# A change to a kernel

A Trainium2 kernel in Tile for eight cores. Each change is traced through the code before it is run; then its result is given, and at the end why.

## The inputs

From the reference program:

~~~python
D_MODEL = 1024
BATCH = 1
SEQ = 512
DEPTH = 2
HEAD_DIM = 64
N_HEADS = D_MODEL // HEAD_DIM
MOBA_HEADS = N_HEADS // 4
DIL_HEADS = N_HEADS - MOBA_HEADS
SB_HEAD_DIM = 128
SB_HEADS = D_MODEL // SB_HEAD_DIM
MOBA_BLOCK = 256
MOBA_TOPK = 3
DILATED_PAIRS = ((128, 1), (512, 4), (2048, 16))
Q_BLOCK = 128
SB_GROUP_BLOCKS = 8
SB_CUM = 64
FFN_DIM = ((8 * D_MODEL // 3 + 127) // 128) * 128
CONV_WIDTH = 3
ROPE_THETA = 10000.0
LN_EPS = 1e-5
N_EVEN = (DEPTH + 1) // 2
N_ODD = DEPTH // 2
DEEPNORM_ALPHA = (2 * DEPTH) ** 0.25
DEEPNORM_BETA = (8 * DEPTH) ** -0.25
kernel_name = "hybrid_moba_dilated_stickbreak_convffn"
_drawn_inputs = setup_float32
def setup_float32(seed: int = 0) -> dict:
    key = jax.random.key(0)
    ks = jax.random.split(key, 20)
    D, F = D_MODEL, FFN_DIM
    sd = D ** -0.5
    def qkv_weight(k0, n):
        a, b, c = jax.random.split(k0, 3)
        wq = jax.random.normal(a, (n, D, D), jnp.float32) * sd
        wk = jax.random.normal(b, (n, D, D), jnp.float32) * sd
        wv = jax.random.normal(c, (n, D, D), jnp.float32) * sd * DEEPNORM_BETA
        return jnp.concatenate([wq, wk, wv], axis=-1)
    return {
        "x": jax.random.normal(ks[0], (BATCH, SEQ, D), jnp.float32),
        "w_qkv_ab": qkv_weight(ks[1], N_EVEN),
        "w_o_ab": jax.random.normal(ks[2], (N_EVEN, D, D), jnp.float32) * sd * DEEPNORM_BETA,
        "w_qkv_c": qkv_weight(ks[3], N_ODD),
        "w_o_c": jax.random.normal(ks[4], (N_ODD, D, D), jnp.float32) * sd * DEEPNORM_BETA,
        "ln_mix_g": 1.0 + 0.02 * jax.random.normal(ks[5], (DEPTH, D), jnp.float32),
        "ln_mix_b": 0.02 * jax.random.normal(ks[6], (DEPTH, D), jnp.float32),
        "w_up": jax.random.normal(ks[7], (DEPTH, D, 2 * F), jnp.float32) * sd * DEEPNORM_BETA,
        "conv_w": jax.random.normal(ks[8], (DEPTH, CONV_WIDTH, 2 * F), jnp.float32) * CONV_WIDTH ** -0.5,
        "conv_b": 0.01 * jax.random.normal(ks[9], (DEPTH, 2 * F), jnp.float32),
        "w_down": jax.random.normal(ks[10], (DEPTH, F, D), jnp.float32) * F ** -0.5 * DEEPNORM_BETA,
        "ln_ffn_g": 1.0 + 0.02 * jax.random.normal(ks[11], (DEPTH, D), jnp.float32),
        "ln_ffn_b": 0.02 * jax.random.normal(ks[12], (DEPTH, D), jnp.float32),
    }
def setup_float32(seed=0):
    import zlib
    import numpy as np
    out = dict(_drawn_inputs(seed))
    spreads = {}
    factors = {'conv_b': 29.443}
    for name, (base, spread) in spreads.items():
        noise = np.random.default_rng([zlib.crc32(name.encode()), seed]).standard_normal(out[name].shape)
        drawn = base * np.exp(spread * noise) if base else spread * noise
        out[name] = __import__('jax').numpy.asarray(drawn.astype(out[name].dtype))
    for name, factor in factors.items():
        out[name] = (out[name] * factor).astype(out[name].dtype)
    return out
def setup_inputs():
    return {k: jnp.asarray(v).astype(jnp.bfloat16) for k, v in setup_float32(0).items()}
~~~

## The kernel

This version passes the check below. Parts that the changes do not touch are left out, as marked.

~~~python
import numpy as np
import ml_dtypes
from concourse import mybir, bass
import concourse.tile as tile
BF = mybir.dt.bfloat16
F32 = mybir.dt.float32
ACT = mybir.ActivationFunctionType
ALU = mybir.AluOpType
AX = mybir.AxisListType
G8 = [list(range(8))]
S, D, F = 512, 1024, 2816
FS = F // 8
ALPHA = float((2 * 2) ** 0.25)
EPS = 1e-5
NEG = -1.0e30
def input_shard_spec():
    return {}
def _tables():
    bf = ml_dtypes.bfloat16
    ident = np.eye(128, dtype=np.float32)
    rot = np.zeros((128, 128), np.float32)
    for h in range(2):
# ... lines 23 to 42 left out
    c = np.tile(np.cos(ang), (4, 1)).astype(np.float32)
    s = np.tile(np.sin(ang), (4, 1)).astype(np.float32)
    rope = np.stack([c, s], 1)
    return cst, masks, rope
def kernel(tc, ins, outs):
# ... lines 48 to 55 left out
    NOSYNC = mybir.DependencyInfo(mybir.DependencyClass.NoSync, mybir.DependencyReason.DATA)
    SYNC = mybir.DependencyInfo(mybir.DependencyClass.Sync, mybir.DependencyReason.DATA)
    with contextlib.ExitStack() as es:
        cp = es.enter_context(tc.sbuf_pool(name="const", bufs=1))
        wp = es.enter_context(tc.sbuf_pool(name="weights", bufs=1))
        ap = es.enter_context(tc.sbuf_pool(name="acts", bufs=1))
        w2p = es.enter_context(tc.sbuf_pool(name="work", bufs=2))
        w3p = es.enter_context(tc.sbuf_pool(name="work3", bufs=3))
        psu = [es.enter_context(tc.psum_pool(name=f"psu{h}", bufs=3)) for h in range(2)]
        pso = [es.enter_context(tc.psum_pool(name=f"pso{h}", bufs=1)) for h in range(2)]
        def psum_u(name, h, shape=(128, 512), dt=F32):
            return psu[h].tile(list(shape), dt, name=name, tag=f"u{h}")
        cst = cp.tile([128, 6, 128], BF, name="cst")
        xall = ap.tile([128, 2, 8 * 512], BF, name="xall", tag="xall")
        xn = xall[:, 0, :].rearrange("p (t d) -> p t d", t=4)
        xo = ap.tile([64, D], BF, name="xo")
        mask = cp.tile([128, 2, 512], BF, name="mask")
        rope = cp.tile([128, 2, 512], F32, name="rope")
# ... lines 74 to 76 left out
        pid = nc.sync.partition_id()
        wqkv, wo, wup, wdn = [None] * 2, [None] * 2, [None] * 2, [None] * 2
        def dma(after=None, **kw):
            d = nc.sync.dma_start(**kw)
            if after is not None:
                tc.add_manual_dep(d.ins, after.ins.name, SYNC, reason="load gate")
            return d
        def load_wqkv(l, after=None):
            src = ins["w_qkv_ab"] if l == 0 else ins["w_qkv_c"]
            w = wp.tile([128, 8, 3, 128], BF, name=f"wqkv{l}")
            for j in range(3):
                dma(after, out=w[:, :, j, :],
                    in_=src[0, :, bass.ds(pid * 128 + j * D, 128)].rearrange("(c p) n -> p c n", p=128))
            wqkv[l] = w
        def load_wo(l, after=None):
            src = ins["w_o_ab"] if l == 0 else ins["w_o_c"]
            w = wp.tile([128, 8, D], BF, name=f"wo{l}", tag=f"wo{l}")
            for h in range(4):
                dma(after, out=w[:, 2 * h:2 * h + 2, :],
                    in_=src[0, 256 * h:256 * h + 256, :].rearrange("(c p) n -> p c n", p=128))
            wo[l] = w
        def load_wup(l, j, after=None):
            if j == 0:
                wup[l] = wp.tile([128, 8, 2, FS], BF, name=f"wup{l}")
            dma(after, out=wup[l][:, :, j, :],
                in_=ins["w_up"][l, :, bass.ds(pid * FS + j * F, FS)].rearrange("(c p) n -> p c n", p=128))
        def load_wdn(l, after=None):
            w = wp.tile([128, 3, D], BF, name=f"wdn{l}")
            dma(after, out=w[:, 0:2, :], in_=ins["w_down"][l, bass.ds(pid * FS, 256), :].rearrange("(j p) d -> p j d", p=128))
            dma(after, out=w[0:96, 2, :], in_=ins["w_down"][l, bass.ds(pid * FS + 256, 96), :])
            wdn[l] = w
        pid_s = nc.gpsimd.partition_id()
        gbrow = cp.tile([2, D], BF, name="gbrow")
        nc.gpsimd.dma_start(out=gbrow[0:1, :], in_=ins["ln_ffn_g"][1:2, :])
        nc.gpsimd.dma_start(out=gbrow[1:2, :], in_=ins["ln_ffn_b"][1:2, :])
        prow = cp.tile([8, D], BF, name="prow")
        for i, n in enumerate(["ln_mix_g", "ln_mix_b", "ln_ffn_g", "ln_ffn_b"]):
            nc.gpsimd.dma_start(out=prow[2 * i:2 * i + 2, :], in_=ins[n][:, :])
        crow = cp.tile([16, FS], BF, name="crow")
        for j in range(2):
            nc.gpsimd.dma_start(out=crow[6 * j:6 * j + 6, :],
                in_=ins["conv_w"][:, :, bass.ds(pid_s * FS + j * F, FS)].rearrange("l j f -> (l j) f"))
            nc.gpsimd.dma_start(out=crow[12 + 2 * j:14 + 2 * j, :], in_=ins["conv_b"][:, bass.ds(pid_s * FS + j * F, FS)])
        load_wqkv(0)
        dma(out=rope[:], in_=rope_d[:, :, :])
        dma(out=mask[:], in_=mask_d[bass.ds(pid, 1), :, :, :].rearrange("o p a b -> (o p) a b"))
        for h in range(2):
            dma(out=xo[32 * h:32 * h + 32, :], in_=x_in[0, bass.ds(pid * 32 + 256 * h, 32), :])
        load_wo(0)
        load_wup(0, 0)
        load_wup(0, 1)
        dma(out=cst[:, 2:6, :], in_=cst_d[:, 2:6, :])
        ident = cst[:, 0, :]
        rot = cst[:, 1, :]
        tri = cst[:, 2, :]
        mones = cst[:, 3, :]
        strict = cst[:, 4, :]
        mean_w = cst[:, 5, :]
        one_t = cp.tile([128, 1], F32, name="one_t")
        lna_t = cp.tile([128, 1], F32, name="lna_t")
        nc.vector.memset(lna_t[:], float(np.log(ALPHA)))
        nc.vector.memset(one_t[:], 1.0)
        warm = cp.tile([128, 512], BF, name="warm")
        nc.vector.memset(warm[:], 0.0)
        vpad = ap.tile([128, 4, 4, 64], BF, name="vpad")
        nc.gpsimd.memset(vpad[:], 0.0)
        qpad = ap.tile([128, 2, 512], BF, name="qpad")
        nc.gpsimd.memset(qpad[:], 0.0)
        def warmup(n, name):
            ps = psum_u(f"warm_{name}", 0)
            for _ in range(n):
                nc.tensor.matmul(ps[:], lhsT=warm[:, 0:128], rhs=warm[:], start=True, stop=True)
        tab = {"pre": None, "name": None, "used": []}
        def table(name):
            if tab["name"] == name:
                return
            pre = nc.scalar.preload_act_table_set(name)
            for u in tab["used"]:
                tc.add_manual_dep(pre.ins, u.name, NOSYNC, reason="act table")
            tab.update(pre=pre, name=name, used=[])
        def act(o, i, func, **kw):
            table("silu_and_others" if func == ACT.Silu else "natural_log_exp_and_others")
            a_ = nc.scalar.activation(o, i, func, **kw)
            tc.add_manual_dep(a_.ins, tab["pre"].ins.name, NOSYNC, reason="act table")
            tab["used"].append(a_.ins)
            return a_
# ... lines 163 to 165 left out
        for c in range(8):
            pt = psum_u(f"xt{c}", c % 2, dt=BF)
            for t in range(4):
                nc.tensor.transpose(pt[:, t * 128:(t + 1) * 128], xn[:, t, c * 128:(c + 1) * 128], ident)
            if c % 2 == 0:
                nc.vector.tensor_copy(xT[:, c, :], pt[:])
            else:
                nc.scalar.copy(xT[:, c, :], pt[:])
        par = cp.tile([128, 8, 8], F32, name="par")
        cpm = cp.tile([128, 3, 16], F32, name="cpm")
        parb = cp.tile([128, 8, 8], BF, name="parb")
        gb = cp.tile([128, 8, 8, 32], BF, name="gb")
        ab = {i: cp.tile([128, 8, 32], F32, name=f"ab{i}") for i in (2, 3, 6)}
        ub = [ap.tile([128, 2, 514], BF, name=f"ub{c}") for c in range(3)]
        for c in range(3):
            nc.gpsimd.memset(ub[c][:, :, 0:2], 0.0)
        res0 = [ap.tile([128, 8, 32], F32, name=f"res0{h}") for h in range(2)]
        def setup_params():
            pt = psum_u("xo_t", 0, dt=BF)
            for c in range(8):
                nc.tensor.transpose(pt[:, c * 64:(c + 1) * 64], xo[:, c * 128:(c + 1) * 128], cst[0:64, 0, 0:64])
# ... lines 187 to 192 left out
            for c in range(3):
                n = 128 if c < 2 else 96
                nc.tensor.transpose(pp[0:n, 64 + c * 16:80 + c * 16], crow[:, c * 128:c * 128 + n], cst[0:16, 0, 0:16])
            nc.vector.tensor_copy(par[:].rearrange("p a b -> p (a b)"), pp[:, 0:64])
# ... lines 197 to 199 left out
            for i in range(8):
                nc.gpsimd.tensor_copy(gb[:, i, :, :], par[:, :, i:i + 1].broadcast_to([128, 8, 32]))
        def alpha_rows(i):
            nc.gpsimd.tensor_scalar(ab[i][:], par[:, :, i:i + 1].broadcast_to([128, 8, 32]), ALPHA, None, op0=ALU.mult)
        dgt = {}
        def conv_diags(l):
            c, n = 2, 96
            for j in range(2):
                for i in range(3):
                    d = cp.tile([128, 128], BF, name=f"dt{l}{j}{i}")
                    nc.vector.tensor_scalar(d[0:n, 0:n], ident[0:n, 0:n], cpm[0:n, c, 6 * j + 3 * l + i:6 * j + 3 * l + i + 1],
                                            None, op0=ALU.mult)
                    dgt[l, c, j, i] = d
        wrows = {}
        def weight_rows(name, w, gi, tiles):
            width = tiles[-1][1] + tiles[-1][2]
            t = cp.tile([2, width], BF, name=f"wr_{name}")
# ... lines 217 to 223 left out
            cols = w2p.tile([128, 16], BF, name=f"wcs_{name}", tag="wcs")
# ... lines 225 to 238 left out
        UPT = [((j, slice(c * 128, min(c * 128 + 128, FS))), j * FS + c * 128, 128 if c < 2 else 96)
               for j in range(2) for c in range(3)]
        QKT = [((j,), j * 128, 128) for j in range(3)]
        def exchange(dst, src, st, **pat):
            with tc.collective(replica_groups=G8, shared_outs=[dst], sems=1, stream=st) as cc:
                (r,) = cc.sems
                inc = cc.remote_dma_broadcast_einops(dst, src, remote_sem=r, **pat)
                cc.wait_inc(r, inc, acquire=[dst])
                return cc.last_trigger
        def a2a(dst, src, st):
            return exchange(dst, src, st, rearrange="R p S f -> S p R f")
        def allgather(dst, src, st):
            return exchange(dst, src, st, repeat="R p f -> S p R f")
        STR = ["sa", "sb"]
        STT = ["ta", "tb"]
        def stats(tag, yb, m_ps):
            sq = w2p.tile([128, 256], BF, name=f"sq_{tag}", tag="ln_sq")
# ... lines 256 to 261 left out
            nm = w2p.tile([128, 32], F32, name=f"nm_{tag}", tag="ln_nm")
            v = w2p.tile([128, 32], F32, name=f"v_{tag}", tag="ln_v")
            nc.vector.tensor_scalar(nm[:], st[:, 0:32], -1.0, None, op0=ALU.mult)
            nc.scalar.activation(v[:], st[:, 0:32], ACT.Square)
            nc.vector.tensor_tensor(v[:], st[:, 32:64], v[:], op=ALU.subtract)
            nc.vector.tensor_scalar(v[:], v[:], 0.0, EPS, op0=ALU.max, op1=ALU.add)
            act(v[:], v[:], ACT.Ln)
            return nm, v
        def norm_send(tag, h, m_ps, rx, gi, bi, last=False):
            yb = w2p.tile([128, 256], BF, name=f"yb_{tag}", tag="ln_yb")
            yg = w2p.tile([128, 256], BF, name=f"yg_{tag}", tag="ln_yg")
            xg = w2p.tile([128, 8, 8, 32], BF, name=f"xg_{tag}", tag="xg")
            rxf = rx[:].rearrange("p a b -> p (a b)")
            with tc.high_priority(offset=300):
                nc.vector.tensor_tensor(yb[:], rxf, m_ps[:, 0:256], op=ALU.add)
                yg_op = nc.vector.tensor_tensor(yg[:], yb[:], gb[:, gi, :, :].rearrange("p a b -> p (a b)"), op=ALU.mult)
            trig = allgather(xg[:].rearrange("p r c t -> p r (c t)"), yg[:], STR[h])
            yf = None
            if not last:
                yf = w2p.tile([128, 8, 32], F32, name=f"yf_{tag}", tag="ln_yf")
                with tc.issue_after(yg_op.ins):
                    nc.vector.tensor_tensor(yf[:].rearrange("p a b -> p (a b)"), rxf, m_ps[:, 0:256], op=ALU.add)
            return dict(tag=tag, h=h, m_ps=m_ps, gi=gi, bi=bi, yb=yb, yf=yf, xg=xg, trig=trig)
        def norm_stats(n):
            tag, h = n["tag"], n["h"]
            sg = w2p.tile([128, 8, 48], F32, name=f"sg_{tag}", tag="lsg")
            msg = w2p.tile([128, 48], F32, name=f"msg_{tag}", tag="msg")
            with tc.high_priority(offset=300):
                nm, v = stats(tag, n["yb"], n["m_ps"])
                act(msg[:, 0:32], v[:], ACT.Exp, scale=-0.5)
                act(msg[:, 32:48].bitcast(BF), v[:], ACT.Exp, scale=0.5)
                nc.vector.tensor_copy(msg[0:1, 32:48].bitcast(BF), nm[0:1, :])
            n["trig"] = allgather(sg[:], msg[:], STT[h])
            if n["yf"] is not None:
                ars = w2p.tile([128, 32], F32, name=f"ars_{tag}", tag="ln_ars")
                act(ars[:], v[:], ACT.Exp, scale=-0.5, bias=lna_t[:])
                n.update(nm=nm, ars=ars)
            return n["xg"], sg
        def residual(n, after):
            tag, h, yf = n["tag"], n["h"], n["yf"]
            rn = w2p.tile([128, 8, 32], F32, name=f"rn_{tag}", tag=f"ln_rn{h}")
            bc = [128, 8, 32]
            with tc.issue_after(after.ins):
                nc.gpsimd.tensor_tensor(yf[:], yf[:], n["nm"][:].unsqueeze(1).broadcast_to(bc), op=ALU.add)
                nc.gpsimd.tensor_tensor(yf[:], yf[:], n["ars"][:].unsqueeze(1).broadcast_to(bc), op=ALU.mult)
                nc.gpsimd.tensor_tensor(yf[:], yf[:], gb[:, n["gi"], :, :], op=ALU.mult)
                nc.gpsimd.tensor_tensor(rn[:], yf[:], ab[n["bi"]][:], op=ALU.add)
            return rn
        def rstd_of(sg, n=128):
            return sg[0:n, :, 0:32]
        def out_proj(l, h, o_ps, res):
            oT = w2p.tile([128, 256], BF, name=f"oT{l}{h}", tag="oT")
            nc.vector.tensor_copy(oT[:, 0:128], o_ps[:, 0:128])
            nc.scalar.copy(oT[:, 128:256], o_ps[:, 128:256])
            oA = w2p.tile([128, 8, 32], BF, name=f"oA{l}{h}", tag="oA")
            trig = a2a(oA[:], oT[:].rearrange("p (s f) -> p s f", s=8), STR[h])
            return oA, trig
        def out_mm(l, h, oA):
            m_ps = pso[h].tile([128, 512], F32, name=f"m{l}{h}", tag="o")
            for c in range(8):
                for r in range(8):
                    nc.tensor.matmul(m_ps[:, c * 32:(c + 1) * 32], lhsT=wo[l][:, r, c * 128:(c + 1) * 128], rhs=oA[:, r, :],
                                     start=(r == 0), stop=(r == 7))
            return m_ps
        def keep_warm(ps, n):
            for _ in range(n):
                nc.tensor.matmul(ps[:, 0:128], lhsT=warm[:, 0:128], rhs=warm[:, 0:128], start=True, stop=True,
                                 skip_group_check=True)
        ups = {}
        def up_mm(l, h, c, xs, js=(0, 1)):
            n = 128 if c < 2 else 96
            if 0 in js:
                if c == 0:
                    ups[l, h, "hT"] = w2p.tile([128, 3, 256], BF, name=f"hT{l}{h}", tag="hT")
                if (l, h, c) not in ups:
                    ups[l, h, c] = psum_u(f"up{l}{h}_{c}", h)
            ps = ups[l, h, c]
            for j in js:
                for k in range(8):
                    nc.tensor.matmul(ps[0:n, j * 256:(j + 1) * 256], lhsT=wup[l][:, k, j, c * 128:c * 128 + n],
                                     rhs=xs["xg"][:, :, k, :], start=(j == 0 and k == 0), stop=False, skip_group_check=True)
        def conv_taps(l, c, j):
            n = 128 if c < 2 else 96
            i = 6 * j + 3 * l
            return [cpm[0:n, c, i + t:i + t + 1] for t in range(3)], cpm[0:n, c, 12 + 2 * j + l:13 + 2 * j + l]
        def up_norm(l, h, c, sg):
            n = 128 if c < 2 else 96
            ps = ups[l, h, c]
            u = ub[c]
            for j in range(2):
                nc.tensor.matmul(ps[0:n, j * 256:(j + 1) * 256],
                                 lhsT=wrows[f"up{l}"][:, j * FS + c * 128:j * FS + c * 128 + n],
                                 rhs=sg[0:2, :, 32:48].bitcast(BF), start=False, stop=True, skip_group_check=True)
            nc.vector.tensor_tensor(u[0:n, :, 2 + 256 * h:258 + 256 * h].rearrange("p j (r t) -> p j r t", r=8),
                                    ps[0:n, :].rearrange("p (j r t) -> p j r t", j=2, r=8),
                                    rstd_of(sg, n).unsqueeze(1).broadcast_to([n, 2, 8, 32]), op=ALU.mult)
        def conv_vec(l, h, c):
            n = 128 if c < 2 else 96
            cvs = []
            for j in range(2):
                (w0, w1, w2), b = conv_taps(l, c, j)
                us = [ub[c][0:n, j, 256 * h + i:256 * h + i + 256] for i in range(3)]
                t = w3p.tile([128, 256], F32, name=f"ct{l}{h}{c}{j}", tag="ct")
                nc.scalar.activation(t[0:n, :], us[2], ACT.Identity, scale=w2, bias=b)
                nc.vector.scalar_tensor_tensor(t[0:n, :], us[1], w1, t[0:n, :], op0=ALU.mult, op1=ALU.add)
                if j == 0:
                    nc.vector.scalar_tensor_tensor(t[0:n, :], us[0], w0, t[0:n, :], op0=ALU.mult, op1=ALU.add)
                else:
                    o = w3p.tile([128, 256], BF, name=f"cv{l}{h}{c}", tag="cc")
                    nc.vector.scalar_tensor_tensor(o[0:n, :], us[0], w0, t[0:n, :], op0=ALU.mult, op1=ALU.add)
                    t = o
                cvs.append(t)
            ups[l, h, c, "cv"] = cvs
        def conv_silu(l, h, c):
            n = 128 if c < 2 else 96
            cvs = ups[l, h, c, "cv"]
            g = w3p.tile([128, 256], BF, name=f"sg{l}{h}_{c}", tag="sg")
            act(g[0:n, :], cvs[0][0:n, :], ACT.Silu)
            nc.vector.tensor_tensor(ups[l, h, "hT"][0:n, c, :], cvs[1][0:n, :], g[0:n, :], op=ALU.mult)
        def conv_pe(l, h, c):
            n = 128 if c < 2 else 96
            ps = ups[l, h, c]
            cvs = []
            for j in range(2):
                o = ps[0:n, j * 256:(j + 1) * 256]
                for i in range(3):
                    nc.tensor.matmul(o, lhsT=dgt[l, c, j, i][0:n, 0:n], rhs=ub[c][0:n, j, 256 * h + i:256 * h + i + 256],
                                     start=(i == 0), stop=(i == 2))
                cvs.append(o)
            g = w3p.tile([128, 256], BF, name=f"sg{l}{h}_{c}", tag="sg")
            act(g[0:n, :], cvs[0], ACT.Silu, bias=conv_taps(l, c, 0)[1])
            nc.vector.scalar_tensor_tensor(ups[l, h, "hT"][0:n, c, :], cvs[1], conv_taps(l, c, 1)[1], g[0:n, :],
                                           op0=ALU.add, op1=ALU.mult)
        def ffn_down(l, h):
            hT = ups[l, h, "hT"]
            sb = w2p.tile([128, 8, 8, 32], BF, name=f"sb{l}{h}", tag="sb")
            rb = w2p.tile([128, 8, 8, 32], BF, name=f"rb{l}{h}", tag="rb")
            for c2 in range(4):
                if c2 == 2:
                    yield None
                ps = psum_u(f"dn{l}{h}_{c2}", h)
                for ci in range(2):
                    c = 2 * c2 + ci
                    for j in range(3):
                        n = 128 if j < 2 else 96
                        nc.tensor.matmul(ps[:, ci * 256:(ci + 1) * 256], lhsT=wdn[l][0:n, j, c * 128:(c + 1) * 128],
                                         rhs=hT[0:n, j, :], start=(j == 0), stop=(j == 2))
                with tc.high_priority(offset=300):
                    src = ps[:].rearrange("p (c s t) -> p s c t", c=2, s=8)
                    if c2 % 2 == 0:
                        nc.scalar.copy(sb[:, :, 2 * c2:2 * c2 + 2, :], src)
                    else:
                        nc.vector.tensor_copy(sb[:, :, 2 * c2:2 * c2 + 2, :], src)
            trig = a2a(rb[:].rearrange("p r c t -> p r (c t)"), sb[:].rearrange("p s c t -> p s (c t)"), STR[h])
            yield rb, trig
        def ffn_reduce(l, h, rb):
            m_ps = pso[h].tile([128, 512], F32, name=f"f{l}{h}", tag="o")
            for r in range(8):
                nc.tensor.matmul(m_ps[:, 0:256], lhsT=ident, rhs=rb[:, r, :, :].rearrange("p c t -> p (c t)"),
                                 start=(r == 0), stop=(r == 7))
            return m_ps
        def proj0(j):
            ps = psum_u(f"qk{j}", j)
            for k in range(8):
                nc.tensor.matmul(ps[:], lhsT=wqkv[0][:, k, j, :], rhs=xT[:, k, :], start=(k == 0), stop=(k == 7))
            c1 = w2p.tile([128, 512], BF, name=f"rc{j}", tag="spt")
            s1 = w2p.tile([128, 512], BF, name=f"rs{j}", tag="a")
            nc.vector.tensor_tensor(c1[:], ps[:], rope[:, 0, :], op=ALU.mult)
            nc.vector.tensor_tensor(s1[:], ps[:], rope[:, 1, :], op=ALU.mult)
            return c1, s1
        def rope_mm(j, cs):
            p2 = psum_u(f"rp{j}", j)
            nc.tensor.matmul(p2[:], lhsT=ident, rhs=cs[0][:], start=True, stop=False)
            nc.tensor.matmul(p2[:], lhsT=rot, rhs=cs[1][:], start=False, stop=True)
            return p2
        kT = ap.tile([128, 512], BF, name="kT")
# ... lines 438 to 450 left out
        nmx = cp.tile([128, 8], F32, name="nmx")
        sm = cp.tile([128, 8], F32, name="sm")
        rs = cp.tile([128, 8], F32, name="rsm")
        def attn0(hf):
            o_ps = pso[hf].tile([128, 512], F32, name=f"oT0_{hf}", tag="o")
            qts = (0, 1) if hf == 0 else (2, 3)
            Ps, dgs = {}, {}
            for h in range(2):
                for qt in qts:
                    W = (qt + 1) * 128
# ... lines 461 to 468 left out
                    P = ap.tile([128, 512], BF, name=f"P{h}{qt}", tag=f"P{h}{qt}")
                    act(P[:, 0:W], s_ps[:, 0:W], ACT.Exp, bias=nmx[:, i:i + 1], accum_out=sm[:, i:i + 1])
                    nc.vector.reciprocal(rs[:, i:i + 1], sm[:, i:i + 1])
                    dg = ap.tile([128, 128], BF, name=f"dg{h}{qt}")
# ... lines 473 to 475 left out
        def attn0_pv(hf, st_):
# ... lines 477 to 479 left out
            def pv():
                h, kb, o0, PT = late.pop(0)
                nc.tensor.matmul(o_ps[:, o0:256], lhsT=vpad[:, kb, 2 * h:2 * h + 2, :].rearrange("p a b -> p (a b)"),
                                 rhs=PT[:, o0:256], start=(h == 0 and kb == 0), stop=(h == 1 and kb == nk - 1),
                                 skip_group_check=True)
            for h in range(2):
                for kb in range(nk):
# ... lines 487 to 492 left out
                    PT = w3p.tile([128, 256], BF, name=f"PT{hf}{h}{kb}", tag="cc")
# ... lines 494 to 512 left out
        m_a = out_mm(0, 0, oAa)
        na = norm_send("m00", 0, m_a, res0[0], 0, 2)
        rows0 = weight_rows("up0", wup[0], 0, UPT)
        next(rows0)
        xa = norm_stats(na)
        m_b = out_mm(0, 1, oAb)
        nb = norm_send("m01", 1, m_b, res0[1], 0, 2)
        conv_diags(0)
        def ffn(l, na, xa, mid1, mid2):
            mid1()
            nb, xb = mid2()
            conv_silu(l, 0, 0)
            up_norm(l, 0, 1, xa[1])
            conv_vec(l, 0, 1)
            conv_silu(l, 0, 1)
            up_mm(l, 0, 2, na)
            up_norm(l, 0, 2, xa[1])
            up_mm(l, 1, 0, nb)
            conv_pe(l, 0, 2)
            up_norm(l, 1, 0, xb[1])
            conv_vec(l, 1, 0)
            conv_silu(l, 1, 0)
            up_mm(l, 1, 1, nb)
            up_norm(l, 1, 1, xb[1])
            conv_vec(l, 1, 1)
            conv_silu(l, 1, 1)
            dn = ffn_down(l, 0)
            next(dn)
            pa, ta = next(dn)
            up_mm(l, 1, 2, nb)
            up_norm(l, 1, 2, xb[1])
            return pa, ta
        box = {}
        def mid1_0():
            up_mm(0, 0, 0, na, (0,))
            next(rows0)
            box["xb"] = norm_stats(nb)
            up_mm(0, 0, 0, na, (1,))
            next(rows0)
            box["ra"] = residual(na, nb["trig"])
            box["rb"] = residual(nb, nb["trig"])
            load_wdn(0, after=nb["trig"])
            load_wqkv(1, after=nb["trig"])
            load_wo(1, after=nb["trig"])
            load_wup(1, 0, after=nb["trig"])
            up_norm(0, 0, 0, xa[1])
            conv_vec(0, 0, 0)
            up_mm(0, 0, 1, na)
        pa, trig_pa = ffn(0, na, xa, mid1_0, lambda: (nb, box["xb"]))
        load_wup(1, 1, after=trig_pa)
# ... lines 563 to 565 left out
        m_a = ffn_reduce(0, 0, pa)
        alpha_rows(6)
        na = norm_send("f00", 0, m_a, box["ra"], 4, 6)
        dn = ffn_down(0, 1)
        next(dn)
        xa = norm_stats(na)
        pb, trig_pb = next(dn)
        next(rowsq)
        qT1 = ap.tile([128, 512], BF, name="qT1", tag="P00")
        kT1 = ap.tile([128, 512], BF, name="kT1", tag="P10")
        v1 = ap.tile([128, 4, 128], BF, name="v1", tag="P01")
        vT1 = ap.tile([128, 512], BF, name="vT1", tag="P11")
        def qkv1_mm(h, xg, j, ps=None):
            if ps is None:
                ps = psum_u(f"qkv1_{h}{j}", h)
            for k in range(8):
                nc.tensor.matmul(ps[:, 0:256], lhsT=wqkv[1][:, k, j, :], rhs=xg[:, :, k, :], start=(k == 0), stop=False)
            return ps
        def qkv1_norm(h, ps3, sg):
            cs = slice(256 * h, 256 * h + 256)
            for j in (2, 0, 1):
                ps = ps3[j]
                nc.tensor.matmul(ps[:, 0:256], lhsT=wrows["qkv"][:, j * 128:(j + 1) * 128], rhs=sg[0:2, :, 32:48].bitcast(BF),
                                 start=False, stop=True)
                dst = (qT1, kT1, vT1)[j][:, cs].rearrange("p (r t) -> p r t", r=8)
                src = ps[:, 0:256].rearrange("p (r t) -> p r t", r=8)
                if j == 0:
                    nc.vector.scalar_tensor_tensor(dst, src, float(128 ** -0.5), rstd_of(sg), op0=ALU.mult, op1=ALU.mult)
                else:
                    nc.vector.tensor_tensor(dst, src, rstd_of(sg), op=ALU.mult)
        def v1_transpose(h):
            pv1 = psum_u(f"v1p{h}", h, dt=BF)
            for t in range(2):
                nc.tensor.transpose(pv1[:, t * 128:(t + 1) * 128], vT1[:, (2 * h + t) * 128:(2 * h + t + 1) * 128], ident)
            nc.vector.tensor_copy(v1[:, 2 * h:2 * h + 2, :].rearrange("p a b -> p (a b)"), pv1[:, 0:256])
        def attn1_z(hf):
            Q0 = 256 * hf
            groups = [[1, 0]] if hf == 0 else [[3, 2], [1, 0]]
            o_ps = pso[hf].tile([128, 512], F32, name=f"oT1_{hf}", tag="o")
            zs, spans, sps = [], {}, []
            for gi, g in enumerate(groups):
                z = psum_u(f"z{hf}{gi}", hf)
                off = 0
                for n_, kb in enumerate(g):
                    q0 = max(Q0, kb * 128)
                    wd = Q0 + 256 - q0
                    spans[kb] = (gi, off, q0, wd)
                    diag = kb * 128 >= Q0
                    if diag:
                        nc.tensor.matmul(z[:, off:off + 128], lhsT=ident, rhs=strict, start=(n_ == 0), stop=False,
                                         skip_group_check=True)
                    nc.tensor.matmul(z[:, off:off + wd], lhsT=kT1[:, kb * 128:kb * 128 + 128], rhs=qT1[:, q0:q0 + wd],
                                     start=(n_ == 0 and not diag), stop=True, skip_group_check=True)
                    off += wd
                zs.append((z, off))
                mn = w2p.tile([128, 512], F32, name=f"mn{hf}{gi}", tag="mn")
                nc.vector.tensor_scalar(mn[:, 0:off], z[:, 0:off], 40.0, None, op0=ALU.min)
                act(mn[:, 0:off], mn[:, 0:off], ACT.Exp)
                act(mn[:, 0:off], mn[:, 0:off], ACT.Ln, bias=one_t[:])
                spt = w2p.tile([128, 512], BF, name=f"sp{hf}{gi}", tag="spt")
                nc.vector.tensor_tensor(spt[:, 0:off], mn[:, 0:off], z[:, 0:off], op=ALU.max)
                sps.append(spt)
            return dict(hf=hf, Q0=Q0, groups=groups, o=o_ps, zs=zs, spans=spans, sps=sps, a=[])
        def attn1_cum(t, gi):
# ... lines 630 to 639 left out
            a = w2p.tile([128, 512], BF, name=f"a{hf}{gi}", tag="a")
            act(a[:, 0:Wt], z[:, 0:Wt], ACT.Exp)
            t["a"].append(a)
        def attn1_av(t, gi):
            for kb in t["groups"][gi]:
                _, off, q0, wd = t["spans"][kb]
                nc.tensor.matmul(t["o"][:, q0 - t["Q0"]:256], lhsT=v1[:, kb, :], rhs=t["a"][gi][:, off:off + wd],
                                 start=(gi == 0 and kb == t["groups"][0][0]), stop=(kb == 0), skip_group_check=True)
        qa = [qkv1_mm(0, na["xg"], j) for j in range(3)]
        qkv1_norm(0, qa, xa[1])
        m_b = ffn_reduce(0, 1, pb)
        nb = norm_send("f01", 1, m_b, box["rb"], 4, 6)
# ... lines 652 to 655 left out
        xb = norm_stats(nb)
        ra = residual(na, nb["trig"])
        rb = residual(nb, nb["trig"])
        rows1 = weight_rows("up1", wup[1], 1, UPT)
        next(rows1)
        next(rows1)
        keep_warm(q0, 14)
        attn1_cum(ta, 0)
        next(rows1)
        attn1_av(ta, 0)
        oAa, _ = out_proj(1, 0, ta["o"], None)
        qb = [qkv1_mm(1, nb["xg"], j, q0 if j == 0 else None) for j in range(3)]
        conv_diags(1)
        alpha_rows(3)
        qkv1_norm(1, qb, xb[1])
        m_a = out_mm(1, 0, oAa)
        na = norm_send("m10", 0, m_a, ra, 1, 3)
        load_wdn(1, after=na["trig"])
        v1_transpose(1)
        tb = attn1_z(1)
        ups[1, 0, 0] = psum_u("up10_0", 0)
        keep_warm(ups[1, 0, 0], 6)
        xa = norm_stats(na)
        keep_warm(ups[1, 0, 0], 26)
        attn1_cum(tb, 0)
        up_mm(1, 0, 0, na, (0,))
        attn1_cum(tb, 1)
        attn1_av(tb, 0)
        up_mm(1, 0, 0, na, (1,))
        attn1_av(tb, 1)
        oAb, _ = out_proj(1, 1, tb["o"], None)
        def mid1_1():
            up_norm(1, 0, 0, xa[1])
            conv_vec(1, 0, 0)
            up_mm(1, 0, 1, na)
            m_b = out_mm(1, 1, oAb)
            box["nb"] = norm_send("m11", 1, m_b, rb, 1, 3)
        def mid2_1():
            nb = box["nb"]
            ups[1, 0, 2] = psum_u("up10_2", 0)
            keep_warm(ups[1, 0, 2], 22)
            xb = norm_stats(nb)
            box["ra"] = residual(na, nb["trig"])
            box["rb"] = residual(nb, nb["trig"])
            return nb, xb
        pa, _ = ffn(1, na, xa, mid1_1, mid2_1)
        xcs, outs_ps = {}, {}
        def finish_mm(h, n, banks):
            xc = w2p.tile([128, 8, 256], BF, name=f"xc{h}", tag="sb")
            xg = n["xg"]
            for tt in range(2):
                nc.vector.tensor_copy(xc[:, :, tt * 128:(tt + 1) * 128].rearrange("p c (r t) -> p c r t", r=4),
                                      xg[:, 4 * tt:4 * tt + 4, :, :].rearrange("p r c t -> p c r t"))
            xcs[h] = xc, [finish_t(h, q, xc) for q in range(banks)]
        def finish_t(h, q, xc):
            tt, dd = q // 2, q % 2
            po = outs_ps.pop((h, q), None)
            if po is None:
                po = psum_u(f"out{h}{q}", h if tt == 0 else 0)
            for i in range(4):
                nc.tensor.matmul(po[:, i * 128:(i + 1) * 128], lhsT=xc[:, 4 * dd + i, tt * 128:(tt + 1) * 128], rhs=ident,
                                 start=(i == 0), stop=False, skip_group_check=True)
            return po
        def finish(h, sg):
            xc, pos = xcs[h]
            rows = w2p.tile([2, 256], BF, name=f"rows{h}", tag="oT")
            rr = w2p.tile([1, 256], F32, name=f"rr{h}", tag="ln_rn0")
            rt = cp.tile([128, 2], F32, name=f"rt{h}")
            on = w2p.tile([128, 2, D], BF, name=f"on{h}", tag="rb")
            nc.vector.tensor_copy(rr[:].rearrange("p (r t) -> p r t", r=8), sg[0:1, :, 0:32])
            nc.scalar.copy(rows[:].rearrange("p (r t) -> p r t", r=8), sg[0:2, :, 32:48].bitcast(BF))
            pr = pso[h].tile([128, 512], F32, name=f"rt_ps{h}", tag="o")
            for t2 in range(2):
                nc.tensor.matmul(pr[:, t2:t2 + 1], lhsT=rr[:, t2 * 128:(t2 + 1) * 128], rhs=one_t[0:1, :], start=True, stop=True)
            nc.vector.tensor_copy(rt[:], pr[:, 0:2])
            for q in range(4):
                tt, dd = q // 2, q % 2
                if q >= len(pos):
                    pos.append(finish_t(h, q, xc))
                po = pos[q]
                nc.tensor.matmul(po[:], lhsT=rows[:, tt * 128:(tt + 1) * 128], rhs=gbrow[:, dd * 512:(dd + 1) * 512],
                                 start=False, stop=True, skip_group_check=True)
                dst = on[:, tt, dd * 512:(dd + 1) * 512]
                if dd == 0:
                    nc.scalar.mul(dst, po[:], rt[:, tt:tt + 1])
                else:
                    nc.vector.tensor_scalar(dst, po[:], rt[:, tt:tt + 1], None, op0=ALU.mult)
                t0 = 256 * h + 128 * tt
                nc.sync.dma_start(out=out[0, t0:t0 + 128, dd * 512:(dd + 1) * 512], in_=dst)
        conv_pe(1, 1, 2)
        m_a = ffn_reduce(1, 0, pa)
        na = norm_send("f10", 0, m_a, box["ra"], 5, 7, last=True)
        dn = ffn_down(1, 1)
        next(dn)
        xa = norm_stats(na)
        pb, _ = next(dn)
        outs_ps[0, 0] = psum_u("out00", 0)
        keep_warm(outs_ps[0, 0], 18)
        finish_mm(0, na, 3)
        outs_ps[1, 0] = psum_u("out10", 1)
        keep_warm(outs_ps[1, 0], 14)
        m_b = ffn_reduce(1, 1, pb)
        nb = norm_send("f11", 1, m_b, box["rb"], 5, 7, last=True)
        keep_warm(outs_ps[1, 0], 10)
        xb = norm_stats(nb)
        keep_warm(outs_ps[1, 0], 8)
        finish(0, xa[1])
        keep_warm(outs_ps[1, 0], 18)
        finish_mm(1, nb, 4)
        finish(1, xb[1])
~~~

## The check

Each version is built for the chip and then run in the instruction-level simulator with its race detector on. The run must end, and the outputs must be finite and agree with the reference within bounds. A version can fail by a data race, a semaphore race, a deadlock, NaN or inf, wrong values, a read of memory that it has not written, or a refusal by the build. The simulator fills memory that was never written with NaN and refuses most reads of bytes that still belong to an earlier tile. Tile gives a tile its slot at its first write; tiles of one tag take their slots in the order in which the code first writes them, while other ready work may be reordered; a deadlock over slots is found when the kernel is built.

## Change 1, to the kernel above

~~~diff
--- before.py
+++ after.py
@@ -126,6 +126,12 @@
         load_wup(0, 0)
         load_wup(0, 1)
         dma(out=cst[:, 2:6, :], in_=cst_d[:, 2:6, :])
+        gbm = cp.tile([2, 128], BF, name="gbm")
+        gfo = cp.tile([1, 128], BF, name="gfo")
+        own = bass.ds(pid * 128, 128)
+        dma(out=gbm[0:1, :], in_=ins["ln_mix_g"][1:2, own])
+        dma(out=gbm[1:2, :], in_=ins["ln_mix_b"][1:2, own])
+        dma(out=gfo[:], in_=ins["ln_ffn_g"][1:2, own])
         ident = cst[:, 0, :]
         rot = cst[:, 1, :]
         tri = cst[:, 2, :]
@@ -175,7 +181,7 @@
         cpm = cp.tile([128, 3, 16], F32, name="cpm")
         parb = cp.tile([128, 8, 8], BF, name="parb")
         gb = cp.tile([128, 8, 8, 32], BF, name="gb")
-        ab = {i: cp.tile([128, 8, 32], F32, name=f"ab{i}") for i in (2, 3, 6)}
+        ab = {i: cp.tile([128, 8, 32], F32, name=f"ab{i}") for i in (2, 6)}
         ub = [ap.tile([128, 2, 514], BF, name=f"ub{c}") for c in range(3)]
         for c in range(3):
             nc.gpsimd.memset(ub[c][:, :, 0:2], 0.0)
@@ -201,6 +207,9 @@
                 nc.gpsimd.tensor_copy(gb[:, i, :, :], par[:, :, i:i + 1].broadcast_to([128, 8, 32]))
         def alpha_rows(i):
             nc.gpsimd.tensor_scalar(ab[i][:], par[:, :, i:i + 1].broadcast_to([128, 8, 32]), ALPHA, None, op0=ALU.mult)
+        eps_t = cp.tile([128, 1], F32, name="eps_t")
+        nc.gpsimd.memset(eps_t[:], EPS)
+        gown = cp.tile([128, 128], BF, name="gown")
         dgt = {}
         def conv_diags(l):
             c, n = 2, 96
@@ -270,7 +279,8 @@
         def norm_send(tag, h, m_ps, rx, gi, bi, last=False):
             yb = w2p.tile([128, 256], BF, name=f"yb_{tag}", tag="ln_yb")
             yg = w2p.tile([128, 256], BF, name=f"yg_{tag}", tag="ln_yg")
-            xg = w2p.tile([128, 8, 8, 32], BF, name=f"xg_{tag}", tag="xg")
+            xg = w2p.tile([128, 8, 264], BF, name=f"xg_{tag}", tag="xg")
+            xg = xg[:].rearrange("p a b -> p (a b)")[:, 0:2048].rearrange("p (r c t) -> p r c t", r=8, c=8)
             rxf = rx[:].rearrange("p a b -> p (a b)")
             with tc.high_priority(offset=300):
                 nc.vector.tensor_tensor(yb[:], rxf, m_ps[:, 0:256], op=ALU.add)
@@ -414,10 +424,55 @@
                         nc.vector.tensor_copy(sb[:, :, 2 * c2:2 * c2 + 2, :], src)
             trig = a2a(rb[:].rearrange("p r c t -> p r (c t)"), sb[:].rearrange("p s c t -> p s (c t)"), STR[h])
             yield rb, trig
+        def ffn_down_tok(l, h):
+            hT = ups[l, h, "hT"]
+            sb = w2p.tile([128, 8, 2, 128], BF, name=f"sb{l}{h}", tag="sb")
+            rb = w2p.tile([128, 8, 256], BF, name=f"rb{l}{h}", tag="rb")
+            for q in range(4):
+                tt, dd = q // 2, q % 2
+                if q == 2:
+                    yield None
+                ps = psum_u(f"dn{l}{h}_{q}", h)
+                for j in range(3):
+                    n = 128 if j < 2 else 96
+                    nc.tensor.matmul(ps[:], lhsT=hT[0:n, j, tt * 128:(tt + 1) * 128],
+                                     rhs=wdn[l][0:n, j, dd * 512:(dd + 1) * 512], start=(j == 0), stop=(j == 2))
+                with tc.high_priority(offset=300):
+                    src = ps[:].rearrange("p (s f) -> p s f", s=4)
+                    if q % 2 == 0:
+                        nc.scalar.copy(sb[:, 4 * dd:4 * dd + 4, tt, :], src)
+                    else:
+                        nc.vector.tensor_copy(sb[:, 4 * dd:4 * dd + 4, tt, :], src)
+            trig = a2a(rb[:], sb[:].rearrange("p s a b -> p s (a b)"), STR[h])
+            yield rb, trig
+        def resid_tok(h, n, sg, after):
+            xw = w2p.tile([128, 8, 1, 32], BF, name=f"xw{h}", tag="oA")
+            rows = w2p.tile([2, 256], BF, name=f"rrow{h}", tag="ln_yg")
+            rr = w2p.tile([1, 256], F32, name=f"rr{h}", tag=f"ln_rn{h}")
+            rt = cp.tile([128, 2], F32, name=f"rxt{h}")
+            rx = cp.tile([128, 2, 128], F32, name=f"rx{h}")
+            with tc.issue_after(after.ins):
+                nc.gpsimd.tensor_copy(xw[:], n["xg"][:, :, bass.ds(pid_s, 1), :])
+                nc.gpsimd.tensor_copy(rows[:].rearrange("p (r t) -> p r t", r=8), sg[0:2, :, 32:48].bitcast(BF))
+                nc.gpsimd.tensor_copy(rr[:].rearrange("p (r t) -> p r t", r=8), sg[0:1, :, 0:32])
+            ps = pso[h].tile([128, 512], F32, name=f"rxp{h}", tag="o")
+            xf = xw[:].rearrange("p r o t -> p (r o t)")
+            for tt in range(2):
+                o = ps[:, tt * 128:(tt + 1) * 128]
+                nc.tensor.matmul(o, lhsT=xf[:, tt * 128:(tt + 1) * 128], rhs=ident, start=True, stop=False, skip_group_check=True)
+                nc.tensor.matmul(o, lhsT=rows[:, tt * 128:(tt + 1) * 128], rhs=gbm[:], start=False, stop=True,
+                                 skip_group_check=True)
+                nc.tensor.matmul(ps[:, 256 + tt:257 + tt], lhsT=rr[:, tt * 128:(tt + 1) * 128], rhs=one_t[0:1, :],
+                                 start=True, stop=True, skip_group_check=True)
+            nc.vector.tensor_scalar(rt[:], ps[:, 256:258], ALPHA, None, op0=ALU.mult)
+            for tt in range(2):
+                nc.vector.tensor_scalar(rx[:, tt, :], ps[:, tt * 128:(tt + 1) * 128], rt[:, tt:tt + 1], None, op0=ALU.mult)
+            return rx
         def ffn_reduce(l, h, rb):
             m_ps = pso[h].tile([128, 512], F32, name=f"f{l}{h}", tag="o")
             for r in range(8):
-                nc.tensor.matmul(m_ps[:, 0:256], lhsT=ident, rhs=rb[:, r, :, :].rearrange("p c t -> p (c t)"),
+                src = rb[:, r, :, :].rearrange("p c t -> p (c t)") if l == 0 else rb[:, r, :]
+                nc.tensor.matmul(m_ps[:, 0:256], lhsT=ident, rhs=src,
                                  start=(r == 0), stop=(r == 7))
             return m_ps
         def proj0(j):
@@ -536,11 +591,15 @@
             up_norm(l, 1, 1, xb[1])
             conv_vec(l, 1, 1)
             conv_silu(l, 1, 1)
-            dn = ffn_down(l, 0)
+            if l == 1:
+                box["rx0"] = resid_tok(0, na, xa[1], nb["trig"])
+            dn = ffn_down(l, 0) if l == 0 else ffn_down_tok(l, 0)
             next(dn)
             pa, ta = next(dn)
             up_mm(l, 1, 2, nb)
             up_norm(l, 1, 2, xb[1])
+            if l == 1:
+                box["rx1"] = resid_tok(1, nb, xb[1], nb["trig"])
             return pa, ta
         box = {}
         def mid1_0():
@@ -666,10 +725,12 @@
         oAa, _ = out_proj(1, 0, ta["o"], None)
         qb = [qkv1_mm(1, nb["xg"], j, q0 if j == 0 else None) for j in range(3)]
         conv_diags(1)
-        alpha_rows(3)
+        pg = psum_u("gown", 1)
+        nc.tensor.matmul(pg[:, 0:128], lhsT=mones[0:1, :], rhs=gfo[:], start=True, stop=True)
+        nc.vector.tensor_scalar(gown[:], pg[:, 0:128], -1.0, None, op0=ALU.mult)
         qkv1_norm(1, qb, xb[1])
         m_a = out_mm(1, 0, oAa)
-        na = norm_send("m10", 0, m_a, ra, 1, 3)
+        na = norm_send("m10", 0, m_a, ra, 1, 3, last=True)
         load_wdn(1, after=na["trig"])
         v1_transpose(1)
         tb = attn1_z(1)
@@ -689,49 +750,73 @@
             conv_vec(1, 0, 0)
             up_mm(1, 0, 1, na)
             m_b = out_mm(1, 1, oAb)
-            box["nb"] = norm_send("m11", 1, m_b, rb, 1, 3)
+            box["nb"] = norm_send("m11", 1, m_b, rb, 1, 3, last=True)
         def mid2_1():
             nb = box["nb"]
             ups[1, 0, 2] = psum_u("up10_2", 0)
             keep_warm(ups[1, 0, 2], 22)
             xb = norm_stats(nb)
-            box["ra"] = residual(na, nb["trig"])
-            box["rb"] = residual(nb, nb["trig"])
             return nb, xb
         pa, _ = ffn(1, na, xa, mid1_1, mid2_1)
-        xcs, outs_ps = {}, {}
-        def finish_mm(h, n, banks):
-            xc = w2p.tile([128, 8, 256], BF, name=f"xc{h}", tag="sb")
-            xg = n["xg"]
+        outs_ps = {}
+        def tok_send(h, m_ps, rx):
+            y = w2p.tile([128, 2, 128], BF, name=f"y{h}", tag="ln_yb")
+            sq = w2p.tile([128, 2, 128], BF, name=f"ysq{h}", tag="ln_sq")
+            msg = w2p.tile([128, 264], BF, name=f"ymsg{h}", tag="ymsg")
+            ya = w2p.tile([128, 8, 264], BF, name=f"ya{h}", tag="xg")
+            sums = msg[:, 256:264].bitcast(F32)
+            with tc.high_priority(offset=300):
+                for tt in range(2):
+                    nc.vector.scalar_tensor_tensor(y[:, tt, :], m_ps[:, tt * 128:(tt + 1) * 128], 1.0, rx[:, tt, :],
+                                                   op0=ALU.mult, op1=ALU.add, accum_out=sums[:, tt:tt + 1])
+                    nc.scalar.activation(sq[:, tt, :], y[:, tt, :], ACT.Square, accum_out=sums[:, 2 + tt:3 + tt])
+                nc.vector.tensor_tensor(msg[:, 0:256].rearrange("p (a b) -> p a b", a=2), y[:],
+                                        gown[:].unsqueeze(1).broadcast_to([128, 2, 128]), op=ALU.mult)
+            allgather(ya[:], msg[:], STR[h])
+            return ya
+        def finish_mm(h, ya):
+            pos = []
+            for q in range(4):
+                tt, dd = q // 2, q % 2
+                po = outs_ps.pop((h, q), None)
+                if po is None:
+                    po = psum_u(f"out{h}{q}", h if tt == 0 else 0)
+                nc.tensor.matmul(po[:].rearrange("p (r f) -> p r f", r=4), lhsT=ident,
+                                 rhs=ya[:, 4 * dd:4 * dd + 4, tt * 128:(tt + 1) * 128],
+                                 start=True, stop=False, skip_group_check=True)
+                pos.append(po)
+                if h == 0 and q == 2:
+                    break
+            return pos
+        def finish_rows(h, ya):
+            ss = cp.tile([128, 4], F32, name=f"ss{h}")
+            d = cp.tile([128, 2], F32, name=f"sd{h}")
+            rt = cp.tile([128, 2], F32, name=f"rt{h}")
+            sr = cp.tile([128, 2, 2], BF, name=f"sr{h}")
+            rows = cp.tile([2, 256], BF, name=f"rows{h}")
+            nc.vector.tensor_reduce(ss[:], ya[:, :, 256:264].bitcast(F32).rearrange("p r k -> p k r"), axis=AX.X, op=ALU.add)
+            nc.vector.scalar_tensor_tensor(d[:], ss[:, 0:2], -1.0 / D, ss[:, 0:2], op0=ALU.mult, op1=ALU.mult)
+            nc.vector.tensor_tensor(d[:], d[:], ss[:, 2:4], op=ALU.add)
+            nc.vector.tensor_scalar(d[:], d[:], 0.0, 1.0 / D, op0=ALU.max, op1=ALU.mult)
+            act(d[:], d[:], ACT.Ln, bias=eps_t[:])
+            nc.vector.tensor_scalar(sr[:, :, 0], ss[:, 0:2], -1.0 / D, None, op0=ALU.mult)
+            act(sr[:, :, 1], d[:], ACT.Exp, scale=0.5)
+            act(rt[:], d[:], ACT.Exp, scale=-0.5)
+            pr = pso[h].tile([128, 1024], BF, name=f"rt_ps{h}", tag="o")
             for tt in range(2):
-                nc.vector.tensor_copy(xc[:, :, tt * 128:(tt + 1) * 128].rearrange("p c (r t) -> p c r t", r=4),
-                                      xg[:, 4 * tt:4 * tt + 4, :, :].rearrange("p r c t -> p c r t"))
-            xcs[h] = xc, [finish_t(h, q, xc) for q in range(banks)]
-        def finish_t(h, q, xc):
-            tt, dd = q // 2, q % 2
-            po = outs_ps.pop((h, q), None)
-            if po is None:
-                po = psum_u(f"out{h}{q}", h if tt == 0 else 0)
-            for i in range(4):
-                nc.tensor.matmul(po[:, i * 128:(i + 1) * 128], lhsT=xc[:, 4 * dd + i, tt * 128:(tt + 1) * 128], rhs=ident,
-                                 start=(i == 0), stop=False, skip_group_check=True)
-            return po
-        def finish(h, sg):
-            xc, pos = xcs[h]
-            rows = w2p.tile([2, 256], BF, name=f"rows{h}", tag="oT")
-            rr = w2p.tile([1, 256], F32, name=f"rr{h}", tag="ln_rn0")
-            rt = cp.tile([128, 2], F32, name=f"rt{h}")
+                nc.tensor.transpose(pr[0:2, tt * 128:(tt + 1) * 128], sr[:, tt, :], ident)
+            nc.vector.tensor_copy(rows[:], pr[0:2, 0:256])
+            return rows, rt
+        def finish(h, ya, pos, rows, rt):
             on = w2p.tile([128, 2, D], BF, name=f"on{h}", tag="rb")
-            nc.vector.tensor_copy(rr[:].rearrange("p (r t) -> p r t", r=8), sg[0:1, :, 0:32])
-            nc.scalar.copy(rows[:].rearrange("p (r t) -> p r t", r=8), sg[0:2, :, 32:48].bitcast(BF))
-            pr = pso[h].tile([128, 512], F32, name=f"rt_ps{h}", tag="o")
-            for t2 in range(2):
-                nc.tensor.matmul(pr[:, t2:t2 + 1], lhsT=rr[:, t2 * 128:(t2 + 1) * 128], rhs=one_t[0:1, :], start=True, stop=True)
-            nc.vector.tensor_copy(rt[:], pr[:, 0:2])
             for q in range(4):
                 tt, dd = q // 2, q % 2
                 if q >= len(pos):
-                    pos.append(finish_t(h, q, xc))
+                    po = psum_u(f"out{h}{q}", 0)
+                    nc.tensor.matmul(po[:].rearrange("p (r f) -> p r f", r=4), lhsT=ident,
+                                     rhs=ya[:, 4 * dd:4 * dd + 4, tt * 128:(tt + 1) * 128],
+                                     start=True, stop=False, skip_group_check=True)
+                    pos.append(po)
                 po = pos[q]
                 nc.tensor.matmul(po[:], lhsT=rows[:, tt * 128:(tt + 1) * 128], rhs=gbrow[:, dd * 512:(dd + 1) * 512],
                                  start=False, stop=True, skip_group_check=True)
@@ -744,22 +829,20 @@
                 nc.sync.dma_start(out=out[0, t0:t0 + 128, dd * 512:(dd + 1) * 512], in_=dst)
         conv_pe(1, 1, 2)
         m_a = ffn_reduce(1, 0, pa)
-        na = norm_send("f10", 0, m_a, box["ra"], 5, 7, last=True)
-        dn = ffn_down(1, 1)
+        ya = tok_send(0, m_a, box["rx0"])
+        dn = ffn_down_tok(1, 1)
         next(dn)
-        xa = norm_stats(na)
         pb, _ = next(dn)
         outs_ps[0, 0] = psum_u("out00", 0)
-        keep_warm(outs_ps[0, 0], 18)
-        finish_mm(0, na, 3)
+        keep_warm(outs_ps[0, 0], 10)
+        pos0 = finish_mm(0, ya)
+        rows, rt = finish_rows(0, ya)
         outs_ps[1, 0] = psum_u("out10", 1)
-        keep_warm(outs_ps[1, 0], 14)
+        keep_warm(outs_ps[1, 0], 10)
         m_b = ffn_reduce(1, 1, pb)
-        nb = norm_send("f11", 1, m_b, box["rb"], 5, 7, last=True)
-        keep_warm(outs_ps[1, 0], 10)
-        xb = norm_stats(nb)
-        keep_warm(outs_ps[1, 0], 8)
-        finish(0, xa[1])
-        keep_warm(outs_ps[1, 0], 18)
-        finish_mm(1, nb, 4)
-        finish(1, xb[1])
+        yb = tok_send(1, m_b, box["rx1"])
+        finish(0, ya, pos0, rows, rt)
+        keep_warm(outs_ps[1, 0], 40)
+        pos1 = finish_mm(1, yb)
+        rows, rt = finish_rows(1, yb)
+        finish(1, yb, pos1, rows, rt)
~~~

### Trace

1. Hunks in order.
 - Loads: `gbm` [2,128], `gfo` [1,128], sync queue, offset `pid*128`.
 - `ab` loses key 3; `eps_t` and `gown` are added.
 - `norm_send`: `xg` becomes 264 wide and is viewed as 2048 contiguous elements.
 - New `ffn_down_tok` (tags sb, rb, u{h}) and `resid_tok` (tags oA, ln_yg, ln_rn{h}, o). `ffn_reduce` branches on `l`.
 - `ffn`: `resid_tok` is called twice when `l == 1`.
 - `pg` (tag u1) replaces `alpha_rows(3)`; m10 and m11 get `last=True`; both layer-1 residuals go.
 - New `tok_send`, `finish_mm`, `finish_rows`, `finish`; the tail is rewired.

2. Removed names. Is `ab[3]`, `box["ra"]` or `n["nm"]` still read for layer 1? `ab[n["bi"]]` is read only in `residual`, now called with bi 2 (m00, m01) and 6 (f00, f01). With `last=True`, `yf` is None and `norm_stats` skips `ars`. The tail reads `box["rx0"]` and `box["rx1"]`, both set inside `ffn(1, ...)` before it returns. No dangling name.

3. The `xg` view. The tile holds 8*264 = 2112 elements; the first 2048 split as (r 8, c 8, t 32), strides 256, 32, 1. Collapsing (c t) gives [128,8,256], matching `yg`. Readers use `xs["xg"][:, :, k, :]` inside 2048; the last 64 elements are unwritten and never read through this view. `ya` has tag xg and the same size, and `allgather(ya[:], msg[:])` fills all 8*264.

4. `ffn_down_tok`, q=0 (tt=0, dd=0): lhsT is `hT[0:n, j, 0:128]`, rhs `wdn[l][0:n, j, 0:512]`, n = 128, 128, 96. The output is 128 tokens by 512 columns, one full bank. The copy lands in `sb[:, 0:4, 0, :]` with s = feature block. q=1 fills s 4..7; q=2 is tt=1, s 0..3; q=3 is tt=1, s 4..7. All 8*2*128 elements are written. The all-to-all puts block S of rank R at `rb[:, R, :]` on core S, so f = (tt, own feature). `ffn_reduce` for l=1 sums `rb[:, r, :]`, r = 0..7, into 256 columns. The sum is over the FFN shards, as needed.

5. `resid_tok` arithmetic. Which chunk is own? `bass.ds(pid_s, 1)` on the c axis selects features pid*128..+127, the same range as `own`. `xf` column r*32+t is token 256h+32r+t, the same order as `hT` columns. Matmul with ident gives [token, feature]. Rows: `sg[0,:,32:48]` carries -mean (row 0 is overwritten by `nm`) and row 1 carries the standard deviation; `gbm` holds gamma, beta. So o = y*g - mean*g + std*b; times ALPHA*rstd that is ALPHA*LN(x), what `rn` held with `ab`. `rt` takes ALPHA times columns 256:258, which hold rstd transposed by `one_t`. Values agree.

6. Can `start=True` on the shared rxp bank lose a sum? Order: o0 start, o0 add, column 256 start; then o1 start, o1 add, column 257 start. The Trainium skill's PSUM page says a first matmul clears the bank's bits, not its data, and that matmuls write in issue order. Each group is closed before the next opens, so nothing is added after a foreign clear.

7. Pool legality. `xw`, `rows`, `rr` are SBUF to SBUF copies on gpsimd, from a gathered tile; PE, not gpsimd, touches PSUM. The runtime offset reaches at most 7*32+31 within a 256-element row. `pid_s` belongs to the gpsimd engine that uses it. No copy reads what the previous one wrote.

8. Slots of `o`. pso[0]: m10, rxp0, f10, rt_ps0; pso[1]: m11, rxp1, f11, rt_ps1. Each predecessor's readers (`norm_send`/stats, `rx`, `tok_send`) come earlier in code and need nothing from the successor. `rt_ps` is BF [128,1024] = 2048 bytes, one bank.

9. `pg = psum_u("gown", 1)` sits after `qb` and before `qkv1_norm(1, qb, ...)`. If `q0` (creation left out) is a u1 tile, all three u1 slots hold `qb` when `pg` wants its first write. Does anything freeing them need `pg`? `qkv1_norm` needs `wrows["qkv"]`, `xb[1]` and `qb`, and allocates no u1 tile. Its matmuls are ready while `pg` waits, so they go first, then its DVE reads release a slot. `v1_transpose(1)` is the next u1 tile, after `pg`. `gown` is read only in `tok_send`. No cycle.

10. `gown` value: `mones[0:1,:]` times `gfo` times -1. This is gamma if `mones` row 0 is -1; `_tables` is left out, so the name and the sign are only consistent, not proved. Both operands start at partition 0 and `cst` slice 3 is loaded.

11. `tok_send`: in0 is PSUM, in1 SBUF: one PSUM input only, which is the limit on the PSUM page. `sums` is `msg[:, 256:264]` as four F32, at byte 512, aligned; columns 0,1 by DVE, 2,3 by ScalarE; `msg[:, 0:256]` by DVE. All 264 elements are written before the gather. Accumulation is in F32, and op1 is add. Could F32 halves carried as bfloat16 matter? Low halves can have a NaN pattern; `bitcast(F32)` reads them back whole and no arithmetic reads them as bfloat16, but whether the gather's read of `msg[:]` as bfloat16 matters is left open here.

12. `finish_rows`: `ya[:, :, 256:264].bitcast(F32)` has row stride 132 words, so reducing over r yields [128,4]. d = (ss2 - ss0²/D)/D clamped at 0, then Ln with eps bias: the variance. `sr[:, :, 0]` = -mean, `sr[:, :, 1]` = std, both written before the transposes. `pr[0:2, tt*128...]` is BF like `sr`, 128 columns each, even and aligned. `rows` [2,256] pairs with `gbrow` (gamma, beta); `rt` = rstd. Output = rstd*(yg - mean*g + std*b), correct.

13. Output banks. h=0: q 0, 1, 2 are three u0 tiles, then `break`; `finish` takes q=3 from u0 after q=0 has been read. h=1: out10 and out11 in u1, out12 and out13 in u0, after `finish(0)`. `keep_warm` writes columns 0:128 of out00/out10, and `finish_mm` then overwrites with `start=True`. The rhs [128,4,128] fills 512 columns as r*128+f, matching dd*512.

14. Other tags. ya0 waits for xg_m10, whose last readers are `up_mm(1,0,2)` and the `xw0` copy, both earlier; ya1 likewise behind m11. on0 and on1 take rb slots after each reduce. ln_yg, ln_rn{h}, oA and ymsg hold no more than two live tiles, and `rr` is 1024 bytes like `rn`. SBUF growth is about 4 KiB net, no total can be formed.

15. Weighing. No certain fault was found. The riskiest new access is the F32 sums inside the bfloat16 message, with an aligned bitcast on both ends; next come the `pg` slot wait, closed by `qkv1_norm` not needing it, and the unseen `mones` sign. The forecast is that it passes.

Verdict before the run: it passes the check (chance of passing: 72 in 100).

### Result

The version deadlocked.

~~~text
concourse.bass_interp.DeadlockException: Deadlock detected!
Tile sg_m11_1832 (needed by I-1862, InstRemoteDMABroadcastHostgenTriggerAnt from kernel.py::252) is waiting for a slot of tag 'lsg' of pool 'work' (bufs=2); all of that tag's slots are held by sg_f01_1306, sg_m10_1603.
Tile gown_1485 (needed by I-1486, InstMatmult from kernel.py::729) is waiting for a slot of tag 'u1' of pool 'psu1' (bufs=3); all of that tag's slots are held by qkv1_10_1291, qkv1_11_1455, qkv1_12_1464.
If the tiles on a line above must be live at the same time, raise bufs= for their tag or give some of them another tag.
Core 0, ins I-1487, InstTensorScalarPtr from kernel.py::730 deadlocked waiting for instruction I-1486, InstMatmult from kernel.py::729 to complete in instruction I-1487
Core 0, ins I-1488, InstMatmult from kernel.py::647 deadlocked waiting for instruction I-1486, InstMatmult from kernel.py::729 to start in instruction I-1488
Core 0, ins I-1489, InstTensorTensor from kernel.py::654 deadlocked waiting for instruction I-1488, InstMatmult from kernel.py::647 to complete in instruction I-1489
Core 0, ins I-1490, InstMatmult from kernel.py::647 deadlocked waiting for instruction I-1488, InstMatmult from kernel.py::647 to start in instruction I-1490
Core 0, ins I-1491, InstTensorScalarPtr from kernel.py::652 deadlocked waiting for instruction I-1490, InstMatmult from kernel.py::647 to complete in instruction I-1491
Core 0, ins I-1492, InstMatmult from kernel.py::647 deadlocked waiting for instruction I-1490, InstMatmult from kernel.py::647 to start in instruction I-1492
Core 0, ins I-1493, InstTensorTensor from kernel.py::654 deadlocked waiting for instruction I-1492, InstMatmult from kernel.py::647 to complete in instruction I-1493
Core 0, ins I-1495, InstMatmult from kernel.py::333 deadlocked waiting for instruction I-1492, InstMatmult from kernel.py::647 to start in instruction I-1495
[cut]
~~~

## Why change 1 failed

Another version passed the same check. Against the failing version (the hunks that bear on the fault; 5 others are left out):

~~~diff
--- before.py
+++ after.py
@@ -464,6 +463,9 @@
                                  skip_group_check=True)
                 nc.tensor.matmul(ps[:, 256 + tt:257 + tt], lhsT=rr[:, tt * 128:(tt + 1) * 128], rhs=one_t[0:1, :],
                                  start=True, stop=True, skip_group_check=True)
+            if h == 0:
+                nc.tensor.matmul(ps[:, 384:512], lhsT=mones[0:1, :], rhs=gfo[:], start=True, stop=True, skip_group_check=True)
+                nc.vector.tensor_scalar(gown[:], ps[:, 384:512], -1.0, None, op0=ALU.mult)
             nc.vector.tensor_scalar(rt[:], ps[:, 256:258], ALPHA, None, op0=ALU.mult)
             for tt in range(2):
                 nc.vector.tensor_scalar(rx[:, tt, :], ps[:, tt * 128:(tt + 1) * 128], rt[:, tt:tt + 1], None, op0=ALU.mult)
@@ -725,9 +727,6 @@
         oAa, _ = out_proj(1, 0, ta["o"], None)
         qb = [qkv1_mm(1, nb["xg"], j, q0 if j == 0 else None) for j in range(3)]
         conv_diags(1)
-        pg = psum_u("gown", 1)
-        nc.tensor.matmul(pg[:, 0:128], lhsT=mones[0:1, :], rhs=gfo[:], start=True, stop=True)
-        nc.vector.tensor_scalar(gown[:], pg[:, 0:128], -1.0, None, op0=ALU.mult)
         qkv1_norm(1, qb, xb[1])
         m_a = out_mm(1, 0, oAa)
         na = norm_send("m10", 0, m_a, ra, 1, 3, last=True)
~~~

The message reports that `gown_1485` needs a slot of tag `u1` in `psu1` (bufs=3), while all three are held by `qkv1_10_1291`, `qkv1_11_1455` and `qkv1_12_1464`, the three tiles of `qb`.

Those tiles stay live until `qkv1_norm(1, qb, xb[1])` adds its last matmul to each and DVE reads it. The change writes `pg = psum_u("gown", 1)` before that call. The matmul into `pg`, I-1486, waits for a slot. I-1488, a matmul of `qkv1_norm`, is listed as waiting for I-1486 "to start". That is an order on the tensor engine, not a data dependence. I-1489, a DVE read of `qkv1_norm`, waits for I-1488. So no slot is released and I-1486 never starts.

The rule comes from the message: the later matmul is held behind the blocked one.

The `lsg` line is likely a consequence: `sg_f01_1306` is the `sg` of `xb`, which the blocked `qkv1_norm(1, qb, xb[1])` has still to read, so its slot is not released for `sg_m11_1832`.

The repair deletes the three `pg` lines and computes `gown` in columns 384:512 of `rxp0`, tag `o`, inside `resid_tok`. That adds no `u1` tile, so the cycle is cured, not hidden.

On a chip. The build stops while the instructions are being ordered, so no program exists and nothing reaches a chip.

The trace in hindsight. Step 9 found the exact place and then closed it wrongly: "Its matmuls are ready while `pg` waits, so they go first". It assumed that ready matmuls overtake a blocked one on the same engine. The check says only that other ready work may be reordered, which is no promise for this pair. The message shows I-1488 waiting for I-1486 to start.

The slot count was printed: `bufs=3`, three `qb` tiles with `h=1`, and a fourth `u1` tile written ahead of their only readers. Step 9 made the count depend on the unseen `q0`; the message lists `qkv1_10_1291` among the three holders, so the condition held. "No cycle" was false on that count.

Step 15 ranked the F32 sums in the bfloat16 message as riskiest and repeated the wrong closing for `pg`. This failure says nothing about that message, because the build stopped before it could be run.

To carry over. When a change adds a tile to a PSUM tag with every slot held, check whether its first write stands in the code before the instructions that release those slots on the same engine; do not rely on reordering to let them pass.
